# A change to a kernel

A Trainium2 kernel in Tile. Each change is traced through the code before it is run; then its result is given, and at the end why.

## The inputs

From the reference program:

~~~python
D_MODEL = 1024
BATCH = 1
SEQ = 512
DEPTH = 1
CHUNK = 64
Q_BLOCK = 128
HEAD_DIM = 64
H_DIFF = 4
H_FOX = 6
H_CHUNK = 6
N_PREV_CHUNKS = 8
REL_CLIP = 128
D_FF = 2816
CONV_WIDTH = 3
PLE_DIM = 256
EPS = 1e-6
NEG_INF = -1e30
W_DIFF = H_DIFF * HEAD_DIM
W_FOX = H_FOX * HEAD_DIM
W_CHUNK = H_CHUNK * HEAD_DIM
MIX_WIDTH = W_DIFF + W_FOX + W_CHUNK
IN_SIZES = (W_DIFF,) * 5 + (W_FOX,) * 3 + (H_FOX,) + (W_CHUNK,) * 3
IN_COLS = sum(IN_SIZES)
IN_SPLITS = tuple(int(c) for c in np.cumsum(IN_SIZES)[:-1])
ALIBI_SLOPES = tuple(2.0 ** (-8.0 * (h + 1) / H_DIFF) for h in range(H_DIFF))
kernel_name = "hymba_style_chunk_causal_hybrid_block"
_drawn_inputs = setup_inputs
def setup_inputs(seed: int = 0) -> dict:
    key = jax.random.key(seed)
    ks = jax.random.split(key, 20)
    f32 = jnp.float32
    nrm = lambda k, shape, s: jax.random.normal(k, shape, f32) * s
    gain = lambda k, shape: 1.0 + 0.05 * jax.random.normal(k, shape, f32)
    return {
        "x": jax.random.normal(ks[0], (BATCH, SEQ, D_MODEL), f32),
        "p": jax.random.normal(ks[1], (DEPTH, BATCH, SEQ, PLE_DIM), f32),
        "ln_mix": gain(ks[2], (DEPTH, D_MODEL)),
        "w_in": nrm(ks[3], (DEPTH, D_MODEL, IN_COLS), D_MODEL ** -0.5),
        "qk_gain": gain(ks[4], (DEPTH, 6, HEAD_DIM)),
        "lam_params": nrm(ks[5], (DEPTH, 4, HEAD_DIM), 0.1),
        "subln_gain": gain(ks[6], (DEPTH, HEAD_DIM)),
        "fgate_bias": jax.random.uniform(ks[7], (DEPTH, H_FOX), f32, 1.0, 4.0),
        "rel_bias": nrm(ks[8], (DEPTH, H_CHUNK, 2 * REL_CLIP + 1), 0.1),
        "w_out": nrm(ks[9], (DEPTH, MIX_WIDTH, D_MODEL), MIX_WIDTH ** -0.5),
        "ln_ffn": gain(ks[10], (DEPTH, D_MODEL)),
        "w_up": nrm(ks[11], (DEPTH, D_MODEL, 2 * D_FF), D_MODEL ** -0.5),
        "conv_w": nrm(ks[12], (DEPTH, CONV_WIDTH, 2 * D_FF), CONV_WIDTH ** -0.5),
        "conv_b": nrm(ks[13], (DEPTH, 2 * D_FF), 0.02),
        "w_down": nrm(ks[14], (DEPTH, D_FF, D_MODEL), D_FF ** -0.5),
        "ln_ple": gain(ks[15], (DEPTH, D_MODEL)),
        "w_ple_gate": nrm(ks[16], (DEPTH, D_MODEL, D_MODEL), D_MODEL ** -0.5),
        "w_ple_proj": nrm(ks[17], (DEPTH, PLE_DIM, D_MODEL), PLE_DIM ** -0.5),
    }
def setup_inputs(seed=0):
    import zlib
    import numpy as np
    out = dict(_drawn_inputs(seed))
    spreads = {}
    factors = {'subln_gain': 2.674, 'rel_bias': 8.0, 'conv_b': 4.475, 'ln_ple': 21.549}
    for name, (base, spread) in spreads.items():
        noise = np.random.default_rng([zlib.crc32(name.encode()), seed]).standard_normal(out[name].shape)
        drawn = base * np.exp(spread * noise) if base else spread * noise
        out[name] = __import__('jax').numpy.asarray(drawn.astype(out[name].dtype))
    for name, factor in factors.items():
        out[name] = (out[name] * factor).astype(out[name].dtype)
    return out
~~~

## The kernel

This version passes the check below. Parts that the changes do not touch are left out, as marked.

~~~python
from contextlib import ExitStack
import concourse.bass as bass
import concourse.tile as tile
from concourse import mybir
from concourse.masks import make_identity
from concourse._compat import with_exitstack
F32 = mybir.dt.float32
F32R = mybir.dt.float32r
BF16 = mybir.dt.bfloat16
AF = mybir.ActivationFunctionType
ALU = mybir.AluOpType
AX = mybir.AxisListType
P = 128
D = 1024
S = 512
NT = S // P
KD = D // P
HD = 64
# ... lines 19 to 42 left out
    f, n, tiles = 2, {"P": 0, "S": 0}, {"P": [], "S": []}
# ... lines 44 to 50 left out
    return tiles["P"], tiles["S"]
# ... lines 52 to 60 left out
def kernel_body(ctx: ExitStack, tc: tile.TileContext, x, xt0, xt, pt_in, small, bias_c,
                             w_in, w_out, w_up, w_usum, w_down, w_dsum, w_dadd, w_ple_gate, w_ple_proj, out):
    nc = tc.nc
    def f32(ap):
        return ap.bitcast(F32)
    cp = ctx.enter_context(tc.tile_pool(name="cp", bufs=1))
# ... lines 67 to 89 left out
    oall = ap.tile([P, 6, S], F32, tag="oall", name="oall")
# ... lines 91 to 93 left out
    onec = cp.tile([P, 1], F32, tag="onec", name="onec")
    dve.memset(onec, 1.0)
# ... lines 96 to 105 left out
    ROOM, NARROW, NEAR = 64, 16, 48
    W = {"pool": pi, "n": 768, "raw": 4, "hi": 8, "lo": 8}
    def load_w(src_fn, nk, m, n, name, eng=dve, gain=None, later=False):
# ... lines 109 to 114 left out
        hi = wp.tile([P, we + ROOM], F32R, tag="whi", bufs=W["hi"], name=f"{name}_h")
        lo = wp.tile([P, we + ROOM], F32R, tag="wlo", bufs=W["lo"], name=f"{name}_l")
        c0 = NEAR if n == 2 * P else 0
        hv, lv = (t[:, c0 : c0 + nk * n].rearrange("p (k c) -> p k c", k=nk) for t in (hi, lo))
        rv = raw[:, : nk * m].rearrange("p (k c) -> p k c", k=nk)
        if later:
            def split():
                act.copy(hv[:, :, :m], rv)
                eng.tensor_tensor(out=lv[:, :, :m], in0=rv, in1=f32(hv[:, :, :m]), op=ALU.subtract)
                return hv, lv
            return split
        if eng == "dma":
            act.copy(hv[:, :, :m], rv)
# ... lines 128 to 133 left out
        if gain is None or eng is nc.gpsimd:
            act.copy(hv[:, :, :m], rv)
            eng.tensor_tensor(out=lv[:, :, :m], in0=rv, in1=f32(hv[:, :, :m]), op=ALU.subtract)
        else:
            for k in range(nk):
                hk, lk, rk = (v[:, k, :m] for v in (hv, lv, rv))
                act.activation(hk, rk, AF.Copy, scale=gain[:, k : k + 1])
                dve.scalar_tensor_tensor(lk, rk, gain[:, k : k + 1], f32(hk), ALU.mult, ALU.subtract)
        return hv, lv
    NRAW, NHI = 7, 7
    RING = {"raw": [], "hi": [], "lo": []}
    def in_turn(what, n):
        ring = RING[what]
        if len(ring) < n:
            tag = what
            if what == "raw" and len(ring) >= W["raw"]:
                tag = ("hi", "lo", "more")[len(ring) - W["raw"]]
            ring.append(pi.tile([P, 768 + ROOM if tag in ("hi", "lo") else 768], F32 if what == "raw" else F32R, tag=f"w{tag}", bufs=W.get(tag, 1), name=f"w_{what}{len(ring)}"))
# ... lines 152 to 157 left out
        before = sum(q < j for q in leads)
        return 2 * c0 + (nb - len(leads) + before) * P if j in leads else c0 + (j - before) * P
    def split(t, n, gain=None, to=None, eng=dve, c0=0, leads=(), lows=None):
        if leads:
            whole = [in_turn(q, NHI) for q in ("hi", "lo")]
            cuts = sorted({0, n // P, *leads, *(j + 1 for j in leads)})
            for i, j in zip(cuts, cuts[1:]):
                c = block_at(i, n // P, c0, leads)
                hi, lo = (q[:, c : c + (j - i) * P] for q in whole)
                act.copy(hi, t[:, i * P : j * P])
                eng.tensor_tensor(out=lo, in0=t[:, i * P : j * P], in1=f32(hi), op=ALU.subtract)
            return whole
        hi, lo = to or [in_turn(q, NHI)[:, c0 : c0 + n] for q in ("hi", "lo")]
        if gain is None:
            act.copy(hi, t[:, :n])
            low = lambda: eng.tensor_tensor(out=lo, in0=t[:, :n], in1=f32(hi), op=ALU.subtract)
            low() if lows is None else lows.append(low)
        else:
            act.activation(hi, t[:, :n], AF.Copy, scale=gain)
            dve.scalar_tensor_tensor(lo, t[:, :n], gain, f32(hi), ALU.mult, ALU.subtract)
        return hi, lo
# ... lines 179 to 182 left out
    def mm3_singly(acc, ah, al, bh, bl, first, last):
        pe.matmul(acc, ah, bh, start=first, stop=False)
        yield
        pe.matmul(acc, ah, bl, start=False, stop=False)
        yield
# ... lines 188 to 192 left out
    def token_stats(t, src, junk):
# ... lines 194 to 196 left out
        nc.gpsimd.tensor_scalar(r[:, 3:4], r[:, 1:2], EPS * HD, None, ALU.mult)
# ... lines 198 to 207 left out
    H = S // 2
    XB = [h[:, 3, 1 : S + 1]] + [oall[:, i, :] for i in range(3)]
    XB += [ap.tile([P, S], F32, tag=tag, bufs=n, name=f"xb{tag}{i}") for tag, n in (("bias", 3), ("fbias", 2)) for i in range(n)]
    WA = [ap.tile([P, S], F32, tag=tag, bufs=4, name=f"wa{tag}{i}")[:, : 3 * P + 6] for tag in "qk" for i in range(4)]
    def load_k(k, eng=nc.sync):
        parts = [(h[:, 3, c], xt0[:, c]) for c in (slice(0, H + 1), slice(H + 1, S + 1))] if k == 0 else [(XB[k], xt[k])]
        for dst, src in parts:
            tc.keep_in_program_order(nc.sync.dma_start(out=dst, in_=src))
        tc.keep_in_program_order(eng.dma_start(out=WA[k], in_=w_in[0][k // 2][:, k % 2, :]))
    def load_x(t):
        tc.keep_in_program_order(nc.sync.dma_start(out=h[:, t, :], in_=x[t * P : (t + 1) * P, :]))
    load_k(0, nc.scalar)
    tc.keep_in_program_order(nc.scalar.dma_start(out=cols, in_=small[:, 0:208]))
    nc.scalar.preload_act_table_set("natural_log_exp_and_others")
    for k in range(1, KD):
        load_k(k)
    first_b = [w(True) for w in in_w(1)]
    for t in range(3):
        load_x(t)
    pe.pinned = True
    wm = bank("t", "warm")
    def warm(n):
        for _ in range(n):
            pe.matmul(wm[:, 0 : 2 * P], wt.broadcast_to([P, P]), wt.broadcast_to([P, 2 * P]), start=True, stop=True)
    UP, DN = slice(0, HD), slice(HD, P)
    HALF = (UP, DN)
    KL = [[ap.tile([P, S], F32R, tag=f"kl{b}{i}", name=f"kl{b}{i}") for i in range(2)] for b in range(2)]
    KL_FREE = list(KL)
    for b in range(2):
        for i in range(2):
            c = HALF[1 - i]
            tc.keep_in_program_order(nc.gpsimd.tensor_scalar(
                KL[b][i][c, :], onec[c, :].broadcast_to([HD, S]), 0.0, 1.0, ALU.mult, ALU.mult))
    DONE = set()
    def done(*key):
        DONE.add(key)
    def need(*keys):
        for key in keys:
            assert key in DONE, key
    def stats(t):
        token_stats(t, h[:, t, :], ap.tile([P, D], BF16, tag="e3", bufs=2, name=f"n1_sq{t}"))
        done("n", t)
    warm(WARM)
    z0 = [bank("zzss"[t], f"A0_z{t}") for t in range(NT)]
    def first_products():
        for k in range(KD):
            n = 3 * P + 6
            if k % 2 == 0:
                wh, wl = (pi.tile([P, 768 + ROOM], F32R, tag=f"w{q}", bufs=W[q], name=f"A0_{k // 2}_{q}") for q in ("hi", "lo"))
            a = slice((k % 2) * n, (k % 2 + 1) * n)
            th, tl = Th[k // 4][:, k % 4, :], Tl[k // 4][:, k % 4, :]
            g = h[:, 3, 0:1] if k == 0 else col(C_MIX, k)
            if k == 0:
                for c in (slice(0, H), slice(H, S)):
                    dve.tensor_scalar(th[:, c], XB[k][:, c], g, 1.0, ALU.mult, ALU.mult)
            elif k == 3:
                dve.tensor_scalar(th, XB[k], g, 1.0, ALU.mult, ALU.mult)
            else:
                act.activation(th, XB[k], AF.Copy, scale=g)
            act.copy(wh[:, a], WA[k])
            dve.tensor_tensor(out=wl[:, a], in0=WA[k], in1=f32(wh[:, a]), op=ALU.subtract)
            dve.scalar_tensor_tensor(tl, XB[k], g, f32(th), ALU.mult, ALU.subtract)
            for i, (ta, w) in enumerate(((Th, wh), (Th, wl), (Tl, wh))):
                for t in range(NT):
                    pe.matmul(z0[t][:, :n], tcol(ta, k, t), w[:, a], start=k == 0 and i == 0, stop=k == KD - 1 and i == 2)
            if k == 1:
                load_x(3)
        ws = [w() for w in first_b]
        for t in range(NT):
            stats(t)
        ev = [in_unit("A0", 0, 3 * P + 6, t, None, []) for t in range(NT)]
        rs = [ev[t][0](rest=False) for t in range(2)]
        for t in range(NT):
            ev[t][1](rs[t])
            if t < 2:
                rs.append(ev[t + 2][0](rest=False))
        for t in range(NT):
            ev[t][0](sums=False)
        return ws
    fgb = ap.tile([P, 6], F32, tag="fgb", name="fgb")
    tc.keep_in_program_order(nc.gpsimd.dma_start(out=fgb, in_=small[:, C_FGB : C_FGB + 6]))
    lam_t = ap.tile([P, 4, HD], F32, tag="e1", bufs=2, name="lam_t")
    tc.keep_in_program_order(nc.gpsimd.dma_start(out=lam_t, in_=small[:, C_LAM : C_LAM + 256].rearrange("p (j c) -> p j c", j=4)))
    gq = cp.tile([P, 8], F32, tag="gq", name="gq")
    nc.gpsimd.tensor_scalar(gq[:, 0:6], cols[:, C_QK : C_QK + 6], HD ** -0.5, 1.0, ALU.mult, ALU.mult)
    nc.gpsimd.tensor_scalar(gq[:, 6:7], col(C_SUB), 1.0 - LAM0, 1.0, ALU.mult, ALU.mult)
# ... lines 294 to 303 stand in the diff
        lam_p = ap.tile([P, 2, HD], F32, tag="e0", bufs=2, name="lam_p")
        dve.tensor_tensor(out=lam_p[:, 0, :], in0=lam_t[:, 0, :], in1=lam_t[:, 1, :], op=ALU.mult)
        dve.tensor_tensor(out=lam_p[:, 1, :], in0=lam_t[:, 2, :], in1=lam_t[:, 3, :], op=ALU.mult)
        lam_s = ap.tile([P, 4], F32, tag="lams", name="lam_s")
        dve.tensor_reduce(out=lam_s[:, 0:2], in_=lam_p, axis=AX.X, op=ALU.add)
        act.activation(lam_s[:, 2:4], lam_s[:, 0:2], AF.Exp)
        nlam = ap.tile([P, 1], F32, tag="nlam", name="nlam")
        dve.tensor_tensor(out=nlam, in0=lam_s[:, 3:4], in1=lam_s[:, 2:3], op=ALU.subtract)
        nc.gpsimd.tensor_scalar(nlam, nlam, -LAM0, 1.0, ALU.add, ALU.mult)
        X["nlam"] = nlam
    fg = oall[:, 3, :].rearrange("p (t c) -> p t c", t=NT)
    dve.memset(fg, 0.0)
    def qk_sums(z, t, name):
        if name == "A0":
            sq = ap.tile([P, 3 * P], F32, tag="e2", bufs=2, name=f"{name}_sq{t}")[:, : 2 * P]
        else:
            sq = ap.tile([P, 2 * P], F32, tag="sq", bufs=1, name=f"{name}_sq{t}")
        act.activation(sq, z[:, 0 : 2 * P], AF.Square)
        rs = ap.tile([P, 8], F32, tag="rs", bufs=3, name=f"{name}_rs{t}")
        dve.tensor_reduce(out=rs[:, 0:4], in_=sq.rearrange("p (g c) -> p g c", c=HD), axis=AX.X, op=ALU.add)
        (dve if name in ("A0", "A0b") else pool).tensor_scalar(rs[:, 0:4], rs[:, 0:4], rstd[:, t, 3:4], None, ALU.add)
        pool.tensor_tensor(out=rs[:, 4:8], in0=rs[:, 0:4], in1=nhalf[:, 0:4], op=ALU.pow)
        return rs
    def qk_scale(z, zn, t, rs):
        dve.scalar_tensor_tensor(zn[:, t, :].rearrange("p (g c) -> p g c", c=HD),
                                       z[:, 0 : 2 * P].rearrange("p (g c) -> p g c", c=HD), HD ** 0.5,
                                       rs[:, 4:8].unsqueeze(2).broadcast_to([P, 4, HD]), ALU.mult, ALU.mult)
    def feature_cols(zn, j, name):
        pt = bank("t", f"{name}_p")
        for t in range(NT):
            pe.transpose(pt[:, t * P : (t + 1) * P], zn[:, t, j * P : (j + 1) * P], ident)
        return pt
    def move(dst, src):
        pool.tensor_scalar(dst, f32(src), 1.0, 1.0, ALU.mult, ALU.mult)
    def split_q(zn, g, name):
        pt = feature_cols(zn, 0, name)
        q0, q1 = (ap.tile([P, S], F32R, tag="q", bufs=4, name=f"{name}_q{i}") for i in range(2))
        lo = ap.tile([P, S], F32R, tag="ql", bufs=1, name=f"{name}_ql")
        act.activation(q0, pt, AF.Identity, scale=g)
        dve.scalar_tensor_tensor(lo, pt, g, f32(q0), ALU.mult, ALU.subtract)
        act.activation(q1[DN], pt[DN], AF.Identity, scale=g[DN, :])
        move(q0[DN], lo[UP])
        move(q1[UP], lo[DN])
        return q0, q1
    def split_k(zn, g, name):
        pt = feature_cols(zn, 1, name)
        k0, k1 = (ap.tile([P, S], F32R, tag="k", bufs=4, name=f"{name}_k{i}") for i in range(2))
        kl = KL_FREE.pop(0)
        act.activation(k0, pt, AF.Identity, scale=g)
        for hh in range(2):
            c = HALF[hh]
            dve.scalar_tensor_tensor(kl[hh][c, :], pt[c, :], g[c, :], f32(k0[c, :]), ALU.mult, ALU.subtract)
        move(k1[DN], k0[DN])
        move(k1[UP], k0[DN])
        move(k0[DN], k0[UP])
        return (k0, k1), kl
    GAIN = {"A": 0, "B": 2, "C": 4}
    V, QK, ZN = {}, {}, {}
    def project(ws, n, t, z, evac, prefetch):
        for k in range(KD):
            wh, wl = ws[k // 2]
            yield from mm3_singly(z[:, :n], tcol(Th, k, t), tcol(Tl, k, t), wh[:, k % 2, :], wl[:, k % 2, :], k == 0, k == KD - 1)
            if k < KD - 1:
                yield
        evac()
        for w in prefetch:
            w()
        yield
    def in_unit(pr, part, n, t, ws, prefetch):
        name = f"{pr}{'b' if part else ''}"
        if t == 0:
            ZN[pr, part] = ap.tile([P, NT, 2 * P], F32, tag="zn", bufs=2, name=f"{name}_zn")
            if part == 0:
                V[pr] = ap.tile([P, NT, 2 * P], F32R, tag="V", bufs=3, name=f"{pr}_V")
        if pr == "A0" and part == 0:
            z = z0[t]
        else:
            z = bank("tots"[t] if pr == "A0" else "z", f"{name}_z{t}")
        def evac(sums=True, rest=True):
            if not rest:
                return qk_sums(z, t, name)
            if part == 0:
                v = V[pr]
                vh = bass.AP(v.tensor, v[:, t, :].offset, [v.ap[0], [192, 2], [1, HD]])
                zv = z[:, 2 * P : 3 * P].rearrange("p (g c) -> p g c", c=HD)
                act.activation(vh, zv, AF.Copy, scale=rstd[:, t, 2:3])
                dve.scalar_tensor_tensor(v[:, t, HD : HD + P].rearrange("p (g c) -> p g c", c=HD), zv,
                                               rstd[:, t, 2:3], f32(vh), ALU.mult, ALU.subtract)
# ... lines 392 to 401 left out
    def qk_cols(pr, part):
# ... lines 403 to 406 left out
        yield
        QK[pr, part] = (q, *split_k(zn, col(C_QK, g + 1), f"{pr}_k{part}"))
        yield
    fk_d = dp.tile([6, S], F32, tag="fk_d", name="fk_d")
    fq = ap.tile([P, NT, 8], F32, tag="fq", name="fq")
    def forget_cumsum():
# ... lines 413 to 417 left out
        act.activation(fa, fa, AF.Ln, bias=onec)
        dve.scalar_tensor_tensor(xv, xv, 0.0, fa, ALU.min, ALU.subtract)
        yield
# ... lines 421 to 424 left out
        dve.tensor_tensor_scan(fs, onec.broadcast_to([P, S]), pf, 0.0, ALU.mult, ALU.add)
        nf = ap.tile([6, S], F32, tag="fbias", bufs=2, name="nf")
        dve.tensor_scalar(nf, fs[0:6, :], -1.0, 1.0, ALU.mult, ALU.mult)
        nc.sync.dma_start(out=fk_d, in_=nf)
        yield
# ... lines 430 to 434 left out
        yield
# ... lines 436 to 438 left out
    def head_bias(kind, hd):
# ... lines 440 to 446 left out
        if kind != "B":
            nc.gpsimd.memset(tb[0:HD, S - HD : S], NEG)
            return lambda qb: [(0, tb[:, S - (qb + 1) * P : S])]
        dg = ap.tile([P, S], F32, tag="fbias", bufs=2, name=f"dg_{hd}")
# ... lines 451 to 454 left out
    def softmax_map(m, hh, qb, bias, rowb, name):
# ... lines 456 to 458 left out
        c = slice(qb * P, L)
# ... lines 460 to 465 left out
        for n, (c0, tab) in enumerate(bias):
            c = slice(c0, c0 + tab.shape[1])
# ... lines 468 to 471 left out
        if rowb is not None:
            dve.tensor_scalar(st[:, 0:1], init, rowb, rowb, ALU.subtract, ALU.add)
            init = st[:, 0:1]
        act.activation(e, e, AF.Exp, scale=-1.0, bias=init, accum_out=st[:, 1:2])
        dve.reciprocal(st[:, 2:3], st[:, 1:2])
        return e, st
    BIAS, PROB, PT, O, PTC_OF = {}, {}, {}, {}, []
    def scores(pr, hh, qbs):
        kind, i = pr[0], int(pr[1])
        hd = 2 * i + hh
        if kind == "B":
            need(("fc",))
        if (pr, hh) not in BIAS:
            BIAS[pr, hh] = head_bias(kind, hd)
            PROB[pr, hh] = []
        for qb in qbs:
            bq = BIAS[pr, hh](qb)
            rowb = fq[:, qb, hd : hd + 1] if kind == "B" else None
            e, st = softmax_map(QK[pr, 0], hh, qb, bq, rowb, f"{pr}_{hh}_{qb}")
            if kind == "A":
                yield
                e2, st2 = softmax_map(QK[pr, 1], hh, qb, bq, rowb, f"{pr}_{hh}_{qb}b")
                pool.tensor_scalar(e2, e2, st2[:, 2:3], X["nlam"], ALU.mult, ALU.mult)
                dve.scalar_tensor_tensor(e, e, st[:, 2:3], e2, ALU.mult, ALU.add)
            else:
                pool.tensor_scalar(e, e, st[:, 2:3], 1.0, ALU.mult, ALU.mult)
            PROB[pr, hh].append(e)
            if hh == 1 and qb == NT - 1:
                KL_FREE.extend(QK[pr, part][2] for part in range(2) if (pr, part) in QK)
            yield
    def prob_cols(pr, hh):
        probs = PROB[pr, hh]
        tiles = []
        for kb in range(2):
            n = (NT - kb) * P
            pt = bank("t", f"{pr}_{hh}_pt{kb}")
            for qb in range(kb, NT):
                pe.transpose(pt[:, (qb - kb) * P : (qb - kb + 1) * P], probs[qb][:, kb * P : (kb + 1) * P], ident)
            th = ap.tile([P, S], F32R, tag="pth", bufs=3, name=f"{pr}_{hh}_pth{kb}")
            tl = ap.tile([P, S], F32R, tag="ptl", bufs=3, name=f"{pr}_{hh}_ptl{kb}")
            act.copy(th[:, :n], pt[:, :n])
            dve.tensor_tensor(out=tl[:, :n], in0=pt[:, :n], in1=f32(th[:, :n]), op=ALU.subtract)
            tiles.append((th[:, :n], tl[:, :n]))
            yield
        assert not PTC_OF
        PTC_OF.append((pr, hh))
        pt = bank("t", f"{pr}_{hh}_ptc")
        pe.transpose(pt[:, P : 2 * P], probs[3][:, 3 * P : 4 * P], ident)
        pe.transpose(pt[:, 2 * P : 3 * P], probs[2][:, 2 * P : 3 * P], ident)
        pe.transpose(pt[:, 3 * P : 4 * P], probs[3][:, 2 * P : 3 * P], ident)
        th, tl = ptc
        act.copy(th[:, P:], pt[:, P:])
        dve.tensor_tensor(out=tl[:, P:], in0=pt[:, P:], in1=f32(th[:, P:]), op=ALU.subtract)
        tiles.append((th[:, 2 * P :], tl[:, 2 * P :]))
        tiles.append((th[:, : 2 * P], tl[:, : 2 * P]))
        PT[pr, hh] = tiles
        yield
    def values(pr, hh):
        need(*(("in", pr, 0, t) for t in range(NT)))
        if pairs.index(pr) >= 6:
            need(("split", pairs.index(pr) - 6))
        if hh == 0:
            O[pr] = oall[:, pairs.index(pr) % 6, :]
        base = hh * HD
        po = bank("o", f"{pr}_{hh}_po")
        for kb in range(NT):
            off = min(kb, 2) * P
            v = V[pr][:, kb, hh * P : (hh + 1) * P]
            for j in range(2):
                pe.matmul(po[:, off:], v, PT[pr, hh][kb][j], start=kb == 0 and j == 0, stop=kb == 3 and j == 1)
            if kb % 2 == 1 and kb < 3:
                yield
        PTC_OF.remove((pr, hh))
        other = HD - base
        tmp = ap.tile([P, S], F32, tag="otmp", bufs=1, name=f"{pr}_{hh}_ot")
        act.copy(tmp[base : base + HD, :], po[other : other + HD, :])
        dve.tensor_tensor(out=O[pr][base : base + HD, :], in0=po[base : base + HD, :],
                                in1=tmp[base : base + HD, :], op=ALU.add)
        done("o" if kind_done(pr) else "o_raw", pr, hh)
        yield
    def kind_done(pr):
        return pr[0] != "A"
    def subln(pr):
        need(("o_raw", pr, 0), ("o_raw", pr, 1))
# ... lines 556 to 563 stand in the diff
        act.activation(y, mt, AF.Ln)
        act.activation(y, y, AF.Exp, scale=-0.5)
        dve.tensor_tensor(out=sq, in0=y, in1=y, op=ALU.mult)
        dve.scalar_tensor_tensor(sq, sq, -0.5, mt, ALU.mult, ALU.mult)
        dve.scalar_tensor_tensor(y, sq, 1.5, y, ALU.add, ALU.mult)
        dve.scalar_tensor_tensor(o, o, gq[:, 6:7], y, ALU.mult, ALU.mult)
        done("o", pr, 0)
        done("o", pr, 1)
        yield
    def split_o(k0, k1, c, eng=dve):
        need(*(("o", pairs[k], hh) for k in range(k0, k1) for hh in range(2)))
        if c.stop == S:
            for k in range(k0, k1):
                done("split", k)
        g, ks = k0 // 4, slice(k0 % 4, (k1 - 1) % 4 + 1)
        o = oall[:, k0 % 6 : (k1 - 1) % 6 + 1, c]
        act.copy(Th[g][:, ks, c], o)
        eng.tensor_tensor(out=Tl[g][:, ks, c], in0=o, in1=f32(Th[g][:, ks, c]), op=ALU.subtract)
    def out_unit(j, ks, wts, prefetch):
        acc = bank("zs"[j % 2] if ks[0] else "z", f"wo_{ks[0]}_{j}")
        c = slice(j % 4 * P, (j % 4 + 1) * P)
        for k in ks:
            wh, wl = (w[:, 0, c] for w in wts[k])
            yield from mm3_singly(acc, wh, wl, Th[k // 4][:, k % 4, :], Tl[k // 4][:, k % 4, :], k == ks[0], k == ks[-1])
            if k != ks[-1]:
                yield
        dve.tensor_tensor(out=hj(j), in0=hj(j), in1=acc, op=ALU.add)
        for w in prefetch:
            w()
        yield
    pairs = ["A0", "A1", "B0", "B1", "B2", "C0", "C1", "C2"]
    steps = {}
    def at(slot, gen, *args, start=1, early=0):
        steps.setdefault(slot, []).append((start, early, gen, args))
    def step(early, g):
        if early:
            with tc.high_priority(offset=early):
                next(g)
        else:
            next(g)
    def run(fill, todo):
        todo = [(start, early, gen(*args)) for start, early, gen, args in todo]
        after = 0
        for j in range(3 * KD):
            next(fill, None)
            while todo and j >= max(todo[0][0], after):
                try:
                    step(*todo[0][1:])
                    after = j + 3
                    break
                except StopIteration:
                    todo.pop(0)
        for _ in fill:
            pass
        for _, early, g in todo:
            try:
                while True:
                    step(early, g)
            except StopIteration:
                pass
    T = {
        "A0a": (7, 8), "A0b": (9, 13), "fc": (11, 5), "A1a": (16, 8), "A1b": (17, 0), "A0s01": (10, 14),
        "A0s02": (10, 14), "A0p0": (12, 16), "A0s11": (13, 12), "A0v0": (12, 21), "A0s12": (14, 0), "A0p1": (15, 18),
        "A0v1": (16, 20), "A0n": (17, 2), "A1s01": (18, 3), "A1s02": (18, 22), "A1p0": (20, 13), "A1s11": (20, 22),
        "A1v0": (22, 2), "A1s12": (21, 5), "A1p1": (23, 5), "A1v1": (25, 1), "A1n": (28, 2), "B0a": (22, 7),
        "B0s0": (24, 2), "B0s1": (24, 5), "B0p0": (25, 2), "B0v0": (25, 8), "B0p1": (26, 2), "B0v1": (26, 8),
        "B1a": (24, 5), "B1s0": (25, 2), "B1s1": (26, 2), "B1p0": (26, 23), "B1v0": (28, 8), "B1p1": (29, 0),
        "B1v1": (29, 9), "B2a": (28, 10), "B2s0": (29, 14), "B2s1": (30, 14), "B2p0": (30, 20), "B2v0": (32, 4),
        "B2p1": (32, 7), "B2v1": (33, 10), "C0a": (32, 9), "C0s0": (33, 18), "C0s1": (34, 14), "C0p0": (34, 23),
        "C0v0": (35, 23), "C0p1": (36, 2), "C0v1": (36, 17), "C1a": (36, 5), "C1s0": (37, 9), "C1s1": (38, 14),
        "C1p0": (38, 16), "C1v0": (40, 5), "C1p1": (40, 7), "C1v1": (41, 0), "C2a": (40, 9), "C2s0": (42, 0),
        "C2s1": (42, 1), "C2p0": (42, 6), "C2v0": (43, 23), "C2p1": (44, 3), "C2v1": (46, 5), "wA0b": (4, 2),
        "wA1a": (0, 0), "wA1b": (1, 0), "wB0a": (3, 0), "wB1a": (2, 1), "wB2a": (2, 0), "wC0a": (1, 1),
        "wC1a": (0, 1), "wC2a": (1, 0), "wO0": (0, 0), "wO1": (0, 0), "wO6": (0, 1),
    }
    EARLY = {
        "C1s1": 80, "B1v0": 20, "C0s1": 20, "C1p0": 20, "B1p1": 20, "A1b": 10, "C0v1": 20, "C2p1": 20,
        "B2v0": 10, "B0a": 10, "A0s12": 20, "B0v0": 40, "A1s11": 80, "B1p0": 20, "A0s11": 40, "C2s1": 40,
        "A1s12": 40, "B2s1": 40, "B1v1": 40, "A0a": 80, "C0s0": 40, "A1s02": 40, "A1p1": 40, "A0p1": 20,
        "B2p0": 80, "A0v0": 40, "A1v0": 80, "C2s0": 20, "A1n": 10, "A1a": 80, "B1s0": 20, "B2a": 40,
# ... lines 644 to 656 left out
    for pr in ("A0", "A1"):
# ... lines 658 to 666 left out
    for pr in ("B0", "B1", "B2", "C0", "C1", "C2"):
        add(pr + "v1", values, pr, 1)
    for pr in ("B0", "B1", "B2", "C0", "C1", "C2"):
# ... lines 670 to 728 left out
    for j, (pr, part, *_) in enumerate(PARTS[1:], 1):
# ... lines 730 to 736 left out
        for t in range(NT):
# ... lines 738 to 740 left out
            if slot >= 37:
                c = slice((slot - 37) * P, (slot - 36) * P)
# ... lines 743 to 746 left out
    split_o(4, 5, slice(3 * P, S))
    split_o(5, 6, slice(0, S))
    for n in range(2):
        for t in range(NT):
# ... lines 751 to 756 left out
            if slot == T["C1v1"][0] + 1:
                split_o(6, 7, slice(0, S))
# ... lines 759 to 762 left out
    split_o(7, 8, slice(0, S))
# ... lines 764 to 767 left out
    mp = ctx.enter_context(tc.tile_pool(name="mp", bufs=1, side="right", reuse_waits="tile"))
# ... lines 769 to 772 left out
    def square(j):
        sq = mtmp(F32, 1, f"sq{j}")
        act.activation(sq, hj(j), AF.Square)
        return sq
    def total(tag, sums):
        pst = bank(tag, "pst")
        pe.matmul(pst, onec.broadcast_to([P, P]), sums, start=True, stop=True)
        return pst
    def roots(pst, rb, mt, sq):
# ... lines 782 to 784 left out
        dve.tensor_tensor(out=sq, in0=rb, in1=rb, op=ALU.mult)
        dve.scalar_tensor_tensor(sq, sq, -0.5, mt, ALU.mult, ALU.mult)
        dve.scalar_tensor_tensor(rb, sq, 1.5, rb, ALU.add, ALU.mult)
    pT, WPP = [], {}
    def ple_splits():
# ... lines 790 to 792 left out
        hl = [mp.tile([P, 7, H], F32R, tag=tag, bufs=3, name=f"pT_{tag}").rearrange("p j c -> p (j c)") for tag in ("ah", "al")]
        pT.extend([t[:, k * S : (k + 1) * S] for t in hl] for k in range(2))
# ... lines 795 to 807 left out
    def ple_keep(j):
        pp = mtmp(F32, 1, f"pps_{j}")
        act.copy(pp, PP[j])
# ... lines 811 to 820 left out
    G, LEFT = {}, {}
    def left_tiles(name):
        return tuple(mp.tile([P, 7, H], F32R, tag=tag, bufs=3, name=f"{name}_{tag}") for tag in ("ah", "al"))
    PRODUCTS = {"1e": (0, "X", True, 1, 0, ALU.add), "S1": (3, "Y", True, 0, 1, ALU.subtract), "S2": (4, "X", False, 0, 0, ALU.add),
                "1o": (2, "Z", True, 1, 0, ALU.add), "1e2e": (5, "X", False, 0, 1, ALU.subtract), "1oS2": (1, "Y", False, 0, 0, ALU.add),
                "2o": (6, "X", False, 1, 1, ALU.subtract)}
# ... lines 827 to 834 left out
    def norm(k):
        HN[k] = mtmp(F32, 1, f"hn{k}")
        dve.scalar_tensor_tensor(HN[k], hj(k), col(C_FFN, k), rb2, ALU.mult, ALU.mult)
        act.copy(Th[k // 4][:, k % 4, :], HN[k])
    def low(k):
        dve.tensor_tensor(out=Tl[k // 4][:, k % 4, :], in0=HN[k], in1=f32(Th[k // 4][:, k % 4, :]), op=ALU.subtract)
# ... lines 841 to 860 left out
    COUNT = {"raw": NRAW, "hi": NHI, "conv": CONV, "pin": 1, "left": 3, "x": 3, "z": 2, "s": 2, "t": 3, "o": 1}
# ... lines 862 to 887 left out
    def split_of(w, deps=(), gain=None, group=None, i=0, c0=0):
        w.c0, w.leads = c0, set()
        w.hi_slot = Slot("hi") if group is None else group.slot
        makes = [w.hi_slot] if not w.hi_slot.users else []
        def do():
            w.hi, w.lo = split(w.t, w.n, gain, None if group is None else group.get(i, w.n), c0=c0, leads=sorted(w.leads))
# ... lines 894 to 897 left out
    def part(w, j, n=P):
        c = block_at(j, w.n // P, w.c0, sorted(w.leads)) if w.leads else j * n
        return w.hi[:, c : c + n], w.lo[:, c : c + n]
# ... lines 901 to 972 left out
    def left(f):
# ... lines 974 to 976 left out
        def one():
            v["r"] = r1, r2 = G[f], G[f + 1]
            if f < 18:
                v["hl"] = left_tiles(f"g{f}")
            else:
                v["hl"] = tuple(q.rearrange("p a b c -> p (a b) c")[:, (f - 18) // 2 * 7 :][:, :7] for q in (Xh, Xl))
            hi, lo = v["hl"]
            v["sm"] = sm = mp.tile([P, 4, H], F32, tag="pin", bufs=1, name=f"sm_{f}")
            tt(out=sm[:, 0], in0=r1[:, H:], in1=r1[:, :H], op=ALU.subtract)
            tt(out=sm[:, 2], in0=r2[:, :H], in1=r1[:, :H], op=ALU.subtract)
        def one_hi():
            (r1, r2), (hi, lo) = v["r"], v["hl"]
            act.copy(hi[:, 0], r1[:, H:])
            act.copy(hi[:, 1:3], r2.rearrange("p (j c) -> p j c", j=2))
        def two():
            (r1, r2), (hi, lo), sm = v["r"], v["hl"], v["sm"]
            dve.scalar_tensor_tensor(sm[:, 1], sm[:, 0], -1.0, r2[:, :H], ALU.mult, ALU.subtract)
            dve.scalar_tensor_tensor(sm[:, 3], sm[:, 1], -1.0, r2[:, H:], ALU.mult, ALU.subtract)
        def two_hi():
            act.copy(v["hl"][0][:, 3:], v["sm"])
        def three():
            (r1, r2), (hi, lo), sm = v["r"], v["hl"], v["sm"]
            tt(out=lo[:, 0], in0=r1[:, H:], in1=f32(hi[:, 0]), op=ALU.subtract)
            tt(out=lo[:, 1:3], in0=r2.rearrange("p (j c) -> p j c", j=2), in1=f32(hi[:, 1:3]), op=ALU.subtract)
        def four():
            (r1, r2), (hi, lo), sm = v["r"], v["hl"], v["sm"]
            tt(out=lo[:, 3:], in0=sm, in1=f32(hi[:, 3:]), op=ALU.subtract)
            LEFT[f] = hi, lo
# ... lines 1005 to 1012 left out
    def up_plain(f):
# ... lines 1014 to 1023 left out
        for g in range(2):
            pe_task(36, some(g, range(6)), [more()], (), [us[g]])
            yield
# ... lines 1027 to 1031 left out
        yield
    def up_seven(f):
        w, need_, first_ = seven_weights(f)
        v = {}
        a = slice(0, H)
# ... lines 1037 to 1053 left out
        def add(q, o, deps):
            def do():
                u = place(0)[:, q]
                act.copy(u, v[o][:, a])
                dve.tensor_tensor(out=u, in0=v["X"][:, a], in1=u, op=ALU.add)
            return Task("do", [AC(H), DV(H)], do, deps, [su[0]] if q == 0 else (), [slots["X"], slots[o]] + ([su[0]] if q else []))
        def keep(q, o, deps, makes=()):
            return Task("do", [AC(H)], lambda: act.copy(place(1)[:, q], v[o][:, a]), deps, makes, [slots[o]] + ([] if makes else [su[1]]))
        def value(deps):
            def do():
                u = place(1)
                dve.tensor_tensor(out=u, in0=v["X"][:, a].unsqueeze(1).broadcast_to([P, 2, H]), in1=u, op=ALU.add)
# ... lines 1066 to 1069 left out
        yield
        p5 = prod("Z2", 6, x(XO), True)
        k2 = keep(0, "Z2", [p5], [su[1]])
        yield
        p2 = prod("Y", 2, x(XD), True)
        k3 = keep(1, "Y", [p2, k2])
        yield
        p3 = prod("X", 3, x(XT), False, [a0])
        yield
        p4 = prod("Y", 4, own(1, 1), False, [k3])
        a1 = add(1, "Y", [p3, p4])
        yield
# ... lines 1082 to 1084 left out
        yield
    class Down:
# ... lines 1087 to 1089 left out
        def product(self, what, phs=None, last=True):
            li, an, begins = PRODUCTS[what][:3]
            for ph in phs or self.phs:
# ... lines 1093 to 1099 left out
                def do(w=w, fs=fs, begin=begin, stop=stop):
                    if begin:
                        self.accs[an] = bank(self.tags[an], f"{self.name}_{an}")
                    for q, f in enumerate(fs):
                        hi, lo = LEFT[f]
                        for t in range(2):
                            mm3(self.accs[an][:, t * H : (t + 1) * H], *part(w, 2 * q + t), hi[:, li], lo[:, li],
# ... lines 1107 to 1124 left out
    def first_loads():
        old("raw", 4)
        old("hi", 4)
# ... lines 1128 to 1135 left out
        q.end = 0.0
    def first_split(f, i, later=False):
        w = first_w[f][0][i]
        lows = [] if later else None
        w.hi, w.lo = split(w.t, w.n, lows=lows)
        w.split.end = 0.0
# ... lines 1142 to 1153 left out
    for j in range(KD):
# ... lines 1155 to 1161 left out
        sq = square(j)
        if j == 1:
            sums = mtmp(F32, 1, "sums")
            pool.tensor_tensor(out=sums, in0=last_sq, in1=sq, op=ALU.add)
        elif j > 1:
            (pool if j < KD - 2 else dve).tensor_tensor(out=sums, in0=sums, in1=sq, op=ALU.add)
        last_sq = sq
# ... lines 1169 to 1203 left out
    def right_sums(i):
        sm, v = Slot("pin"), {}
        def one():
            (a0, b0), (a1, b1) = ((HN[k][:, :H], HN[k][:, H:]) for k in (2 * i, 2 * i + 1))
            v["m"] = m = mp.tile([P, 4, H], F32, tag="pin", bufs=1, name=f"xs{i}")
            dve.tensor_tensor(out=m[:, XD], in0=a0, in1=b0, op=ALU.subtract)
            dve.scalar_tensor_tensor(m[:, XT], b1, -1.0, m[:, XD], ALU.mult, ALU.subtract)
        def two():
            m = v["m"]
            for j in range(2):
                dve.scalar_tensor_tensor(m[:, XE + j], m[:, XT], -1.0, HN[2 * i + j][:, :H], ALU.mult, ALU.subtract)
            act.copy(Xh[:, :, i, :], m)
        def three():
            dve.tensor_tensor(out=Xl[:, :, i, :], in0=v["m"], in1=f32(Xh[:, :, i, :]), op=ALU.subtract)
# ... lines 1218 to 1254 left out
    def down_pieces():
        for ph in range(2):
            for n in range(2):
                d = Down((ph,), n, DT)
                for what in PRODUCTS:
                    d.product(what)
                    yield
        for n, whats in enumerate(FIRST):
            DL.append(Down((2, 3), n, ({"X": "z", "Y": "s", "Z": "o"} if n else DT)))
            for what in whats:
                DL[n].product(what, (2,), False)
                yield
# ... lines 1267 to 1273 left out
    def split3(n, b, c):
        g, ks, ts = n, slice(2 * c, 2 * c + 2), slice(b * H, (b + 1) * H)
        dh, dl = (T[g][:, ks, ts] for T in (Th, Tl))
        def do():
            act.copy(dh, hblk(b, n, c))
            dve.tensor_tensor(out=dl, in0=hblk(b, n, c), in1=f32(dh), op=ALU.subtract)
# ... lines 1280 to 1322 left out
    def gate(j, c0, c1, at_k={}):
        c = slice(c0, c1)
# ... lines 1325 to 1379 left out
        q.after = [d for d in dict.fromkeys(q.after) if d is not q and d not in q.deps]
# ... lines 1381 to 1427 left out
        _, q.end, clock = trial(q)
# ... lines 1429 to 1482 left out
    for i, (shape, dtype) in enumerate(_OUTS):
# ... lines 1484 to 1490 left out
~~~

## The check

Each version is built for the chip and then run in the instruction-level simulator with its race detector on. The run must end, and the outputs must be finite and agree with the reference within bounds. A version can fail by a data race, a semaphore race, a deadlock, NaN or inf, wrong values, a read of memory that it has not written, or a refusal by the build. The simulator fills memory that was never written with NaN and refuses most reads of bytes that still belong to an earlier tile. Tile gives a tile its slot at its first write; tiles of one tag take their slots in the order in which the code first writes them, while other ready work may be reordered; a deadlock over slots is found when the kernel is built.

## Change 1, to the kernel above

~~~diff
--- before.py
+++ after.py
@@ -294,10 +294,10 @@
     dist = oall[:, 5, :]
     tc.keep_in_program_order(
         nc.gpsimd.iota(dist, [[-1, S]], base=384, channel_multiplier=1, allow_small_or_imprecise_dtypes=True))
-    bones = oall[:, 4, 0:P]
-    nc.gpsimd.memset(bones, 0.0)
-    nc.gpsimd.memset(bones[0:HD, 0:HD], 1.0)
-    nc.gpsimd.memset(bones[HD:P, HD:P], 1.0)
+    bones = ap.tile([P, P], F32R, tag="bones", name="bones")
+    for c in (slice(0, HD), slice(HD, P)):
+        for j in range(2):
+            nc.gpsimd.tensor_scalar(bones[c, j * HD : (j + 1) * HD], onec[c, :].broadcast_to([HD, HD]), float(c.start == j * HD), 1.0, ALU.mult, ALU.mult)
     X = {}
     def lam_init():
         dve.scalar_tensor_tensor(dist, dist, -1.0, dist, ALU.mult, ALU.max)
@@ -556,8 +556,13 @@
         o = O[pr]
         sq = ap.tile([P, S], F32, tag="otmp", bufs=1, name=f"{pr}_osq")
         act.activation(sq, o, AF.Square)
+        hi, lo = (ap.tile([P, S], F32R, tag="fbias", bufs=2, name=f"{pr}_sq{q}") for q in "hl")
+        act.copy(hi, sq)
+        dve.tensor_tensor(out=lo, in0=sq, in1=f32(hi), op=ALU.subtract)
+        yield
         pm = bank("o", f"{pr}_pm")
-        pe.matmul(pm, bones, sq, start=True, stop=True)
+        pe.matmul(pm, bones, hi, start=True, stop=False)
+        pe.matmul(pm, bones, lo, start=False, stop=True)
         mt = ap.tile([P, S], F32, tag="fbias", bufs=2, name=f"{pr}_mt")
         dve.tensor_scalar(mt, pm, 1.0 / HD, EPS, ALU.mult, ALU.add)
         y = ap.tile([P, S], F32, tag="fbias", bufs=2, name=f"{pr}_y")
~~~

### Trace

1. The diff, hunk by hunk.
 - Hunk 1: `bones` moves from `oall[:, 4, 0:P]` (F32, pool `ap`, tag `oall`) to its own `[P, P]` F32R tile, pool `ap`, tag `bones`. Three `memset` calls become four `nc.gpsimd.tensor_scalar` writes of `[64, 64]` blocks.
 - Hunk 2: `subln` gains `hi`, `lo` (F32R, `[P, S]`, tag `fbias`, bufs 2), one `act.copy`, one subtract and a `yield`. One F32 matmul into `pm` (tag `o`) becomes two F32R matmuls, `start=True, stop=False` and then `start=False, stop=True`. The tiles `mt` and `y` of tag `fbias` stay.

2. Values of `bones`. For c = 0:64, j = 0, `float(c.start == j * HD)` compares 0 with 0 and gives 1.0. For j = 1 it compares 0 with 64 and gives 0.0. For c = 64:128, j = 0 compares 64 with 0 and gives 0.0, and j = 1 compares 64 with 64 and gives 1.0. The source is `onec`, written by `dve.memset(onec, 1.0)` well before, so each block is 1·s·1. The four blocks cover partitions 0..127 and columns 0..127, all 16384 elements. The block-diagonal matrix is the same as before, and 0 and 1 are exact in F32R.

3. Legality of those writes. Input `onec[c, :].broadcast_to([HD, HD])` is SBUF F32 with step 0, and the output is SBUF F32R on the same partitions. GpSimd touches no PSUM here. The `KL` initialisation has the same operand form with dtype F32R and `[HD, S]`. Is the cross-engine read of `onec` ordered? Tile tracks the read after the DVE write of `onec`, and the tile is whole before the first block. The instruction is legal as written.

4. Who else used `oall[:, 4, 0:P]`? `O[pr] = oall[:, pairs.index(pr) % 6, :]` gives slice 4 to B2 (index 4), written in `values`. A0n and A1n at slots 17 and 28 read `bones`; B2v0 is at slot 32. With the move, slice 4 is free earlier, and no printed read of `bones` expects the old bytes. `fg` is slice 3 and `dist` is slice 5, so neither loses an initial value. XB uses `oall` slices 0..2. Nothing is left unwritten by removing the memsets, because `values` writes both halves of its slice for hh = 0 and 1.

5. Space. The new tile takes 128·4 = 512 bytes per partition in `ap`. `hi` and `lo` share an existing tag with `bufs=2`, and `[P, S]` F32R is 2048 bytes, the same as `mt`, so the tag does not grow. The pool total cannot be formed from printed lines, and 512 bytes is a small growth.

6. Slot rotation on `fbias`: two slots, and the first writes in code order are `hi` (ACT), `lo` (DVE), `mt` (DVE), `y` (ACT). Does a tile need a slot whose holder is released only later?
 - `hi` takes slot a and `lo` takes slot b. The readers of `hi` are the subtract and matmul 1; the only reader of `lo` is matmul 2.
 - `mt` takes slot a after matmul 1. Its write also needs `pm`, which needs both matmuls, so the wait points backwards.
 - `y` takes slot b after matmul 2. Its write reads `mt`, which is later still.
 - `mt` and `y` are released by the second `scalar_tensor_tensor` and the final `o` write.
 Within one `subln` call the chain has no cycle.

7. Now the `yield` between `lo` and `pm`. At that point `hi` and `lo` hold both `fbias` slots while other generators may issue. Which other code writes a `fbias` tile? `nf` in `forget_cumsum`, and `dg_{hd}` in `head_bias` for kind B. Suppose `dg` is first written in the gap: it takes a slot after `hi` is read by matmul 1, which comes later in code. In code order `dg`'s first write then precedes matmul 1. Is that a cycle? `dg`'s slot waits on matmul 1, on PE; matmul 1 waits on `hi`, `bones` and a bank of tag `o`, and, with `pe.pinned = True`, stands behind the PE instructions traced before it. For a cycle, matmul 1 or the bank would have to depend on `dg`.

8. Follow that bank. `pm = bank("o", ...)` shares tag `o` with `po` in `values`. A `po` of a pair whose probabilities come from `dg` would have to be written earlier in code than `pm`, hence within the gap. The gap is one step of `run`: after a step, `after = j + 3`, so the next step of this `todo` comes three products later. The loop always serves `todo[0]` first, so within one slot another generator only starts when the first has stopped. The yield inside `subln` therefore does not let another entry of the same list in between; `todo.pop(0)` occurs only on StopIteration. The fill generator runs in the gap, and it calls `project` or `out_unit`, with `mm3_singly`, evac and prefetch; none of the printed ones writes a `fbias` tile.

9. After the fill, the remaining entries run `while True: step(early, g)`, so each one runs to its end before the next. Thus no `fbias` tile, no `otmp` tile and no `o` bank of another unit falls between the halves on the printed path. PE in the gap runs projection matmuls on `z` banks. `sq` (tag `otmp`, bufs 1) is read later by `dve.tensor_tensor(out=sq, in0=y, in1=y)`, so it keeps its slot through the gap, and `values`' `tmp` of that tag cannot start there.

10. Is the schedule long enough? A0n sits at slot 17 with start 2 and A1n at 28 with start 2. The generator now has two `yield` lines. The next step after the first is at j + 3 at the earliest, and leftovers finish after the fill. `done("o", pr, 0)` must precede `need` in `split_o`. The first `run` ends with every entry exhausted, so `done` is set within the same slot, and the calls for O splits come in slots 37 and on. Any entry behind A0n in slot 17's list may be shifted by three products but still finishes in its slot.

11. Early priority: A1n has `EARLY` 10. `step` wraps each `next(g)` in `tc.high_priority`, and the new first step has it as well as the second. Could raised priority invert first writes within `fbias`? Tile keeps a tag's first writes in code order, so no slot is handed out wrongly.

12. The two matmuls. Both are F32R by F32R: `bones` [128,128] stationary, `hi`/`lo` [128,512] moving, output 512 fp32 = 2048 bytes, one bank. `start=True` on the first clears the bits of the bank over all four quadrants and overwrites; the second accumulates, as the Trainium skill states for matmuls with and without `first_mm` in the PSUM page. Both are on PE, and no other group opens in that bank between, the two lines being adjacent. `dve.tensor_scalar(mt, pm, ...)` reads after the second, by a tracked dependency.

13. Values. `hi` is `sq` rounded to F32R by `act.copy`, and `lo` the remainder `sq − hi`, itself rounded; `f32(hi)` is the bitcast of the rounded bits. The sum with weight 1 leaves an error far below that of one rounding. Squares of `o` are finite, and `mt` = mean + 1e-6 stays positive for `AF.Ln`. The DVE subtract has two SBUF inputs, both starting at partition 0, so no quadrant mismatch arises.

14. Weighing. The riskiest new access is `hi`/`lo` taking both `fbias` slots across a `yield`; the line `while todo and j >= max(todo[0][0], after)` with `todo.pop(0)` only on StopIteration keeps other units out. The left-out middle of the schedule (lines 644 to 740) could hold another user, which printed lines do not show. The forecast is that the version passes.

Verdict before the run: it passes the check (chance of passing: 86 in 100).

### Result

The version passed the check.

## Why change 1 passed

A near version was refused by the build:

~~~text
AssertionError: memset: ap has dtype dt.float32r, which MEMSET cannot write (the compiler back end fails NEFF generation with NCC_IXCG864, an ISA check); memset a float32 bitcast of the access pattern instead, ap.bitcast(dt.float32), which fills it with the constant's float32 bits (a float32r matmul truncates the low 12 mantissa bits of whatever the tile holds)
  line 1492, in kernel: kernel_body(tc, **args)
  line 298, in kernel_body: nc.gpsimd.memset(bones, 0.0)
~~~

From that version to this one:

~~~diff
--- before.py
+++ after.py
@@ -295,8 +295,8 @@
     tc.keep_in_program_order(
         nc.gpsimd.iota(dist, [[-1, S]], base=384, channel_multiplier=1, allow_small_or_imprecise_dtypes=True))
-    bones = oall[:, 4, 0:P].bitcast(F32R)
-    nc.gpsimd.memset(bones, 0.0)
-    nc.gpsimd.memset(bones[0:HD, 0:HD], 1.0)
-    nc.gpsimd.memset(bones[HD:P, HD:P], 1.0)
+    bones = ap.tile([P, P], F32R, tag="bones", name="bones")
+    for c in (slice(0, HD), slice(HD, P)):
+        for j in range(2):
+            nc.gpsimd.tensor_scalar(bones[c, j * HD : (j + 1) * HD], onec[c, :].broadcast_to([HD, HD]), float(c.start == j * HD), 1.0, ALU.mult, ALU.mult)
     X = {}
     def lam_init():
~~~

The weak point is the dtype of `bones`. It became F32R so that `pe.matmul(pm, bones, hi, start=True, stop=False)` and its `lo` partner can run with F32R on both operands, and something must fill an F32R tile. The near version kept `nc.gpsimd.memset(bones, 0.0)` on `oall[:, 4, 0:P].bitcast(F32R)`. The build stopped at that line: "ap has dtype dt.float32r, which MEMSET cannot write". That rule comes from the message.

Here `nc.gpsimd.tensor_scalar(bones[c, j * HD : (j + 1) * HD], onec[c, :].broadcast_to([HD, HD]), float(c.start == j * HD), 1.0, ALU.mult, ALU.mult)` fills the tile through another instruction. Its input is F32 `onec` and its output F32R. The `KL` initialisation already writes F32R tiles that way. Four 64-by-64 blocks cover all 128 by 128 elements with 1.0 on the diagonal blocks and 0.0 elsewhere. The message says an F32R matmul truncates the low 12 mantissa bits; 0 and 1 lose nothing.

In `subln`, `bufs=2` gives `hi` and `lo` both `fbias` slots; both matmuls read them before the code first writes `mt` and `y`, so slots pass on in code order. The first matmul has `start=True` and the second adds, which the Trainium skill's PSUM page describes.

The trace in hindsight. The forecast was right. Step 3 decided it, by finding the `KL` writes of the same form, though it never asked why the memsets had to go.

Step 6 is false in "`mt` and `y` are released by the second `scalar_tensor_tensor` and the final `o` write": `mt` is last read by the first of the three, `dve.scalar_tensor_tensor(sq, sq, -0.5, mt, ALU.mult, ALU.mult)`. Step 7 asks "Which other code writes a `fbias` tile?" and names `nf` and `dg`; `XB` also allocates two tiles of that tag, and the first of them, `XB[7]`, is written in `load_k` and read in `first_products`. Step 9 is false in saying that `sq` "is read later by `dve.tensor_tensor(out=sq, in0=y, in1=y)`": that line only writes `sq`, and the later reads are in `dve.scalar_tensor_tensor(sq, sq, -0.5, mt, ALU.mult, ALU.mult)` and `dve.scalar_tensor_tensor(y, sq, 1.5, y, ALU.add, ALU.mult)`; that `sq` keeps its slot through the gap still holds.

Step 10's list order and split slots rest on left-out lines, as step 14 says of the schedule. The pass settles the space, the slots across the `yield` and, for the simulator, the values; nothing about the chip was run.

To carry over. When a matmul operand's tile is changed to F32R, check the instruction that fills it: by this message a memset of a float32r access pattern is refused, while a `tensor_scalar` writing F32R from an F32 source built here.
